# A change to a kernel

A Trainium2 kernel in raw Bass. Each change is traced through the code before it is run; then its result is given, and at the end why.

## The inputs

From the reference program:

~~~python
D_MODEL = 1024
BATCH = 1
SEQ = 512
DEPTH = 2
HEAD_DIM = 64
N_EVEN = (DEPTH + 1) // 2
N_ODD = DEPTH // 2
NORM_EPS = 1e-6
D_FF = ((8 * D_MODEL // 3 + 255) // 256) * 256
POOL_WINDOWS = (2, 4, 8, 16)
POOL_GROUPS = len(POOL_WINDOWS)
POOL_WIDTH = D_MODEL // 4
POOL_GC = POOL_WIDTH // POOL_GROUPS
ATTN_Q_HEADS = (3 * D_MODEL // 4) // HEAD_DIM
ATTN_KV_HEADS = ATTN_Q_HEADS // 3
GQA_GROUP = ATTN_Q_HEADS // ATTN_KV_HEADS
WINDOW = 128
ATTN_BLOCK = 128
ROPE_THETA = 10000.0
EVEN_IN = POOL_WIDTH + (ATTN_Q_HEADS + 2 * ATTN_KV_HEADS) * HEAD_DIM
EVEN_MIX = POOL_WIDTH + ATTN_Q_HEADS * HEAD_DIM
CONV_CH = D_MODEL // 2
CONV_K = 31
SSM_INNER = D_MODEL
SSM_HEAD_DIM = 64
SSM_HEADS = SSM_INNER // SSM_HEAD_DIM
SSM_GROUPS = 4
SSM_STATE = 128
SSM_CONV = 4
SSM_CHUNK = 128
SSM_XBC = SSM_INNER + 2 * SSM_GROUPS * SSM_STATE
ODD_IN = 2 * CONV_CH + SSM_INNER + SSM_XBC + 2 * SSM_HEADS
ODD_MIX = CONV_CH + SSM_INNER
GRID_W = 64
Q_BLOCK = 128
EPS = 1e-6
def setup_inputs(seed=0):
    out = dict(first_inputs(seed))
    for name, value in second_inputs(seed + 1).items():
        if name != "x":
            out[name + "_2"] = value
    return out
def setup_inputs(seed=0):
    import zlib
    import numpy as np
    out = dict(_drawn_inputs(seed))
    spreads = {}
    factors = {'ev_sink': 8.0,
     'cv_ln_b': 4.383,
     'ssm_conv_b': 2.782,
     'q_norm_g_2': 7.412,
     'k_norm_g_2': 7.501,
     'q_a_norm_g_2': 5.779}
    for name, (base, spread) in spreads.items():
        noise = np.random.default_rng([zlib.crc32(name.encode()), seed]).standard_normal(out[name].shape)
        drawn = base * np.exp(spread * noise) if base else spread * noise
        out[name] = jnp.asarray(drawn.astype(out[name].dtype))
    for name, factor in factors.items():
        out[name] = (out[name] * factor).astype(out[name].dtype)
    return out
~~~

## The kernel

This version passes the check below. Parts that the changes do not touch are left out, as marked.

~~~python
from contextlib import ExitStack
import concourse.bass as bass
import numpy as np
from concourse import mybir
P = 128
S = 512
D = 1024
KD = D // P
F = 2816
NF = F // P
EPS = 1e-6
RING = 6
# ... lines 13 to 18 left out
PIECE = 256
# ... lines 20 to 23 left out
ACCS = 5
STAT, SPREAD = 5, 6
# ... lines 26 to 29 left out
HD = 64
# ... lines 31 to 36 left out
EVEN_ORDER += [("val", 0), ("rot", 9), ("val", 1), ("turn", 0), ("turn", 1)]
CONV_K, CONV_T = 31, 4
SSM_K = 4
# ... lines 40 to 46 stand in the diff
ALU = mybir.AluOpType
ACT = mybir.ActivationFunctionType
F32 = mybir.dt.float32
F32R = mybir.dt.float32r
class Counts:
# ... lines 52 to 56 left out
        self.squares = 0
        self.norms = 0
        self.xr = 0
        self.xn = 0
        self.units = 0
# ... lines 62 to 64 left out
    def at(self, name):
        return self.marks.get(name, 0)
    def copy(self):
        k = Counts()
        k.blocks, k.tiles, k.hidden, k.sums, k.squares = self.blocks, self.tiles, self.hidden, self.sums, self.squares
        k.norms, k.xr, k.xn, k.units, k.heads = self.norms, self.xr, self.xn, self.units, self.heads
        k.rounded = self.rounded
        k.marks = dict(self.marks)
        return k
    def add(self, name, n):
        self.marks[name] = self.at(name) + n
class Chain:
    def __init__(self, eng, sem):
        self.eng, self.sem, self.n = eng, sem, 0
# ... lines 79 to 82 left out
    def link(self, ins):
        self.eng.wait_ge(self.sem, self.step(ins))
def build(nc, t, stop=99):
    with ExitStack() as ctx:
        def sb(name, shape, dt=F32):
            return ctx.enter_context(nc.sbuf_tensor(name, shape, dt))
        def sem(name):
            return ctx.enter_context(nc.semaphore(name))
        def over(under, *tensors):
            with ExitStack() as same:
# ... lines 93 to 99 stand in the diff
        w_lo = sb("w_lo", [P, RING, 1024], F32R)
        w_hi = sb("w_hi", [P, RING, 1024], F32R)
        ident = sb("ident", [P, P])
        meancol = sb("meancol", [P, 6])
        gains = sb("gains", [P, 20, KD])
        stat = sb("stat", [P, 2, 48])
# ... lines 106 to 111 stand in the diff
        sig, h = work[:, 0:2, :], work[:, 2:4, :]
        pbuf = work[:].rearrange("p (g a) s -> p g a s", a=2)
        raw = work[:, 2:6, :]
# ... lines 115 to 121 left out
        odd_fixed = [("o_tab", [P, 2 + 2 * P], F32), ("o_small", [P, 234], F32), ("o_a", [32, 2], F32),
                     ("o_r", [32, S], F32), ("o_dt", [P, 4, 32], F32), ("o_nr", [P, 4, 32], F32),
# ... lines 124 to 135 stand in the diff
        tab2 = [("b_tab", [P, 4 * S + 2 * P], F32), ("b_small", [P, 24], F32)]
        head2 = [("c_hi", [P, QR + KR, S], F32R), ("c_lo", [P, QR + KR, S], F32R)]
        mid2 = [("b_qk", [P, RAWS, S], F32), ("b_va", [P, S], F32), ("b_rot", [P, P], F32), ("gap2", [P, 2 * S - P], F32)]
        b_tab, b_small, c_hi, c_lo, b_qk, b_va, b_rot, _, b_qn, b_qr, b_kn, b_kr, b_vb = over(
# ... lines 140 to 147 left out
        hh = sb("hh", [P, NF, S], F32R)
        hl = sb("hl", [P, NF, S], F32R)
        with ExitStack() as same:
            scores = [same.enter_context(nc.psum_tensor(f"scores{i}", [P, 2, S], F32)) for i in range(2)]
        bank = [ctx.enter_context(nc.psum_tensor(f"bank{i}", [P, S], F32)) for i in range(8)]
# ... lines 153 to 155 left out
        w_rounded, w_rest = sem("w_rounded"), sem("w_rest")
        blocks_done, acc_drained = sem("blocks_done"), sem("acc_drained")
# ... lines 158 to 160 left out
        x_ready, x_squared = sem("x_ready"), sem("x_squared")
        squares_added, c_added = sem("squares_added"), sem("c_added")
        squares_summed, std_ready = sem("squares_summed"), sem("std_ready")
        h_ready = sem("h_ready")
        rstd_ready, spread_ready = sem("rstd_ready"), sem("spread_ready")
        xn_ready, xh_ready, xl_ready = sem("xn_ready"), sem("xh_ready"), sem("xl_ready")
# ... lines 167 to 170 left out
        pooled, pool_rounded, pool_split = sem("pooled"), sem("pool_rounded"), sem("pool_split")
        scores_ready, rowmax_ready, probs_ready = sem("scores_ready"), sem("rowmax_ready"), sem("probs_ready")
        sums_inverted, probs_scaled = sem("sums_inverted"), sem("probs_scaled")
        turned_a, turned_b, copied_a, copied_b = sem("turned_a"), sem("turned_b"), sem("copied_a"), sem("copied_b")
        attended, head_rounded, head_split = sem("attended"), sem("head_rounded"), sem("head_split")
        a_ready, glu_done, xbc_done, z_done = sem("a_ready"), sem("glu_done"), sem("xbc_done"), sem("z_done")
        xbc_convolved, conv_tap, conv_added, conv_product = (
            sem(n) for n in ("xbc_convolved", "conv_tap", "conv_added", "conv_product"))
# ... lines 179 to 185 stand in the diff
        scanned, pair_read, gated = sem("scanned"), sem("pair_read"), sem("gated")
        up_done, rstd2_ready, cn_ready = sem("up_done"), sem("rstd2_ready"), sem("cn_ready")
        gate_ready, merged, merged_rounded, merged_split = (sem(n) for n in ("gate_ready", "merged", "merged_rounded", "merged_split"))
        block = ctx.enter_context(nc.Block())
        def block_done(g):
            return g + 1
        def acc_free(n):
            return n + 1
        def drained(n):
            return ACCS + n + 1
        widths = []
        rounded = [0]
        def half(h):
# ... lines 199 to 218 left out
        def three(pe, out, slot, k, hi, lo, first, last):
            wh, wl = w_hi[:, slot, k * P:(k + 1) * P], w_lo[:, slot, k * P:(k + 1) * P]
            pe.matmul(out, wh, hi, start=first, stop=False)
            pe.matmul(out, wh, lo, start=False, stop=False)
            return pe.matmul(out, wl, hi, start=False, stop=last)
# ... lines 224 to 227 left out
        def sum_squares(pe, src, first, mean=0, to=STAT):
            for n in range(4):
                mm = pe.matmul(bank[to][:, n:n + 1], src[:, n * P:(n + 1) * P], meancol[:, mean:mean + 1],
                               start=first and n == 0, stop=True, skip_group_check=True)
            mm.then_inc(squares_summed, 1)
        def spread(pe, c, to=SPREAD):
            pe.wait_ge(rstd_ready, c.norms + 1)
            for n in range(4):
                mm = pe.transpose(bank[to][:, n * P:(n + 1) * P], stat[:, 1, n:n + 1].to_broadcast([P, P]), ident[:])
            mm.then_inc(spread_ready, 1)
        def std(act, c, n, source=STAT):
            act.wait_ge(squares_summed, c.squares + n)
            act.activation(stat[:, 0, 0:4], bank[source][:, 0:4], ACT.Sqrt, bias=EPS).then_inc(std_ready, 1)
# ... lines 241 to 363 left out
        def pre_act(act, e, gain, first, y=None, short=False):
# ... lines 365 to 436 left out
        def pre_end(c, first):
# ... lines 438 to 440 left out
            c.norms += 1
            c.add("std", 1)
            c.add("sq", 2 * KD)
# ... lines 444 to 468 stand in the diff
                    scaled(k + 1)
                dve.wait_ge(xh_ready, c.xn + k + 1)
                dve.tensor_tensor(xl[:, k, :], tmp[:, k % 2, :], xh[:, k, :].bitcast(F32), ALU.subtract)\
                   .then_inc(xl_ready, 1)
            dve.wait_ge(xl_ready, c.xn + KD)
# ... lines 474 to 481 stand in the diff
        def y_act(act, c, m, y):
            act.wait_ge(sum_used, c.sums + m + 1)
            act.wait_ge(acc_drained, drained(c.tiles + m))
            act.activation(sq[:, m % 2, :], y[:, m, :], ACT.Square).then_inc(y_squared, 1)
# ... lines 486 to 493 left out
        def y_sum(dve, c, m):
            dve.wait_ge(y_squared, c.at("ysq") + m + 1)
            dve.wait_ge(sum_used, 2 + c.sums + m)
            dve.tensor_tensor(sqsum[:], sqsum[:], sq[:, m % 2, :], ALU.add).then_inc(sum_used, 1)
# ... lines 498 to 563 left out
        def stream_sp(sp, g, arr, n, at=None, then=None):
# ... lines 565 to 568 left out
        def stream_pool(pool, g, n):
            for j in range(n):
                rest_block(pool, g + j)
        def xs_of(hi, lo, n, first=0):
# ... lines 573 to 582 left out
        def y_begin(dve, ch):
            ch.link(dve.memset(sqsum[:], 0.0))
        def out_pe(pe, c, e, parts, first=0):
# ... lines 586 to 589 left out
        def out_act(act, c, nblk, g0, y, done=0):
            load_sqrt(act)
            for m in range(KD - 1):
                for b in range(nblk):
                    if nblk * m + b >= done:
# ... lines 595 to 603 stand in the diff
        def attend_pe(pe, c, units, turned, fill):
# ... lines 605 to 659 left out
                        ch.link(dve.scalar_tensor_tensor(out=r[:, 2:4], in0=r[:, 0:2], scalar=-u["scale"], in1=u["nsink"],
                                                         op0=ALU.mult, op1=ALU.min))
# ... lines 662 to 666 left out
                        dve.tensor_scalar(r[:, 2:4], r[:, 0:2], -u["scale"], None, ALU.mult).then_inc(rowmax_ready, 1)
# ... lines 668 to 823 left out
        def even_dve(dve, ch, c):
# ... lines 825 to 888 left out
            dve.wait_ge(acc_drained, drained(c.tiles + len(EVEN_ORDER) - 1))
            dve.wait_ge(rotated, 8)
            attend_dve(dve, ch, c, even_units(), even_turned)
            k = c.copy()
            k.tiles += len(EVEN_ORDER)
            out_dve(dve, ch, k, 1, c.blocks + 12, y)
# ... lines 895 to 908 stand in the diff
                sp.wait_ge(blocks_done, block_done(c.blocks - 1))
                sp.dma_start(o_tab[:], t["tab_odd"]).then_inc(odd_loaded, 16)
                sp.dma_start(o_small[:], t["od_small"]).then_inc(odd_loaded, 16)
# ... lines 912 to 916 left out
        def odd_pool(pool, c):
# ... lines 918 to 923 left out
            for q, j in enumerate(TAPS[1:]):
# ... lines 925 to 927 left out
                ch.link(pool.tensor_tensor(o_cv[:, 3, a:b], o_cv[:, 3, a:b], o_product[:, q % 2, a + d:b + d], ALU.add))
                if loaded < ODD_LINS:
# ... lines 930 to 947 stand in the diff
            return o_small[:, CW + i * CONV_K + j:CW + i * CONV_K + j + 1]
        def conv(eng, i, j, out):
            d = j - CONV_K // 2
# ... lines 951 to 954 left out
            return eng.scalar_tensor_tensor(out=out[:, a:b], in0=o_g[:, i, a + d:b + d], scalar=w,
                                            in1=out[:, a:b], op0=ALU.mult, op1=ALU.add)
        def odd_end(c):
# ... lines 958 to 972 stand in the diff
            rows = work[0:32, 2, :]
            for at, (kind, n) in enumerate(ORDER_ODD):
                tile = c.tiles + at
                out = bank[tile % ACCS]
                if kind == "lin":
                    if n >= FIRST:
# ... lines 979 to 984 stand in the diff
                    if kind == "tb":
                        mm = pe.matmul(out[0:32, tok], o_dt[:, q, :], ident[:], start=True, stop=True)
                    else:
# ... lines 988 to 1080 stand in the diff
        def odd_act(act, c):
            act.wait_ge(odd_loaded, 32)
            act.activation(o_a[:, 0:1], o_small[0:32, ALOG:ALOG + 1], ACT.Exp).then_inc(a_ready, 1)
            B, T = c.blocks, c.tiles
            def product(q):
                if q >= 2:
                    act.wait_ge(conv_tap, q)
# ... lines 1088 to 1093 stand in the diff
                i = n - 2 * CONV_T
                if 0 <= i < 16:
                    act.wait_ge(xbc_drained, i + 1)
                    act.activation(tile, work[:, 2 + i % 2, :], ACT.Identity, bias=o_small[:, SB + i:SB + i + 1],
                                   scale=o_small[:, SW + i * SSM_K + 2:SW + i * SSM_K + 3]).then_inc(xbc_begun, 1)
                if n:
                    round_ahead(act, B + n)
# ... lines 1101 to 1107 stand in the diff
                    act.activation(work[:, i % 2, :], work[:, i % 2, :], ACT.Sigmoid).then_inc(glu_done, 1)
                elif 2 * CONV_T <= n < 2 * CONV_T + 16:
                    i = n - 2 * CONV_T
                    dst = (o_x[:, i, :] if i < 8 else o_b[:, i - 8, :] if i < 12 else o_c[:, i - 12, :])
                    act.wait_ge(xbc_convolved, i + 1)
# ... lines 1113 to 1137 stand in the diff
            round_ahead(act, B + LAST)
            for s, (head, st) in enumerate(ssm_units()):
                act.wait_ge(decays_spread, s + 1)
                if s >= WEIGHTS:
# ... lines 1142 to 1169 stand in the diff
                act.activation(xh[:, j, :], tmp[:, j % 2, :], ACT.Copy).then_inc(xh_ready, 1)
            k.tiles = T + len(ORDER_ODD)
            out_act(act, k, 2, B + LAST, o_y, 1)
        def odd_dve(dve, ch, c):
# ... lines 1174 to 1184 left out
            def tap():
# ... lines 1186 to 1190 left out
                ins = conv(dve, i, j, bank[DWC + i][:])
                if j == TAPS[-1]:
                    ins.then_inc(conv_made, 1)
                else:
                    last[i] = ch.step(ins)
            A, Bq, C, Dq = (work[0:32, q, :] for q in (2, 3, 4, 5))
# ... lines 1197 to 1202 stand in the diff
                    dve.wait_ge(acc_drained, drained(T + at))
                    dve.scalar_tensor_tensor(out=o_bt, in0=o_at, scalar=-1.0, in1=o_at, op0=ALU.mult, op1=ALU.min).then_inc(dt_arg, 1)
                    continue
                if kind == "tb":
                    dve.wait_ge(side_done, side + 2)
                    dve.tensor_scalar(Bq, src[0:32, :], o_a[:, 1:2], None, ALU.mult).then_inc(acc_drained, 1)
# ... lines 1209 to 1241 left out
                if n < 2 * CONV_T + 16:
# ... lines 1243 to 1254 left out
                    for j, (a, b, d) in ((0, (2, S, -2)), (1, (1, S, -1)), (3, (0, S - 1, 1))):
# ... lines 1256 to 1258 left out
                        ins = dve.scalar_tensor_tensor(out=o[:, a:b], in0=src[:, a + d:b + d], scalar=w(j), in1=o[:, a:b],
# ... lines 1260 to 1262 left out
                        else:
                            ins.then_inc(xbc_convolved, 1)
                elif n == 2 * CONV_T + 16:
                    dve.wait_ge(xbc_done, 16)
                    dve.sem_inc(acc_drained, 2)
                    dve.tensor_tensor(A, src[0:32, :], factor[0:32, :], ALU.mult).then_inc(acc_drained, 1)
                    dve.wait_ge(acc_drained, drained(T + at))
                    dve.tensor_scalar(A, A, o_small[0:32, DTB:DTB + 1], None, ALU.add).then_inc(dt_arg, 1)
# ... lines 1271 to 1277 stand in the diff
                    ch.link(dve.tensor_scalar(o_ct, o_bt, 2.0, None, ALU.add))
# ... lines 1279 to 1288 left out
                    dve.tensor_scalar(o_at, steps, 1e-38, None, ALU.max).then_inc(steps_ready, 1)
# ... lines 1290 to 1351 stand in the diff
        CQ, KV, GK, GQ = 0, 1, 2, 3
# ... lines 1353 to 1791 left out
        for kind, _ in PHASES:
# ... lines 1793 to 1944 left out
def rotation(n, width, first=0):
# ... lines 1946 to 1954 left out
        half = dim // 2
# ... lines 1956 to 1980 left out
        half = slice(g % 2 * HD, g % 2 * HD + HD)
# ... lines 1982 to 2006 left out
    ins, ups, kvs, gates, outs, smalls, fup, fdown = ([] for _ in range(8))
# ... lines 2008 to 2042 left out
~~~

## The check

Each version is built for the chip and then run in the instruction-level simulator with its race detector on. The run must end, and the outputs must be finite and agree with the reference within bounds. A version can fail by a data race, a semaphore race, a deadlock, NaN or inf, wrong values, a read of memory that it has not written, or a refusal by the build. The simulator fills memory that was never written with NaN and refuses most reads of bytes that still belong to an earlier tile.

## Change 1, to the kernel above

~~~diff
--- before.py
+++ after.py
@@ -40,7 +40,7 @@
 SH, SG, SN = 16, 4, 128
 ODD_LINS = 2 * CONV_T + 16 + 1 + 8
 LOG_TERMS = 7
-WEIGHTS, SCAN = 6, 3
+WEIGHTS, LAG = 10, 6
 QR, KR = 3, 2
 RAWS = 5
 QK = 96
@@ -93,7 +93,7 @@
                 return [same.enter_context(nc.sbuf_tensor(name, shape, dt)) for name, shape, dt in tensors]
         x = sb("x", [P, KD, S])
         y, = over("xh", ("y", [P, KD, S], F32))
-        o_xt, o_e = over("xh, xl", ("o_xt", [P, 4, D], F32), ("o_e", [P, WEIGHTS, 640], F32))
+        o_e, = over("xh, xl", ("o_e", [P, WEIGHTS, 640], F32))
         xh = sb("xh", [P, KD, S], F32R)
         xl = sb("xl", [P, KD, S], F32R)
         w_raw, = over("w_lo", ("w_raw", [P, RING, 1024], F32))
@@ -106,6 +106,7 @@
         red = sb("red", [P, 4, 12])
         sqsum = sb("sqsum", [P, S])
         tmp = sb("tmp", [P, 2, S])
+        g_lo, = over("work", ("g_lo", [P, CONV_T, S], F32R))
         work = sb("work", [P, KD, S])
         sq = work[:, 6:8, :]
         factor = sqsum[:]
@@ -124,12 +125,12 @@
                      ("o_mask", [P, 2, P], BF16), ("identb", [P, P], BF16), ("o_r3", [96, S], BF16), ("o_part", [32, S], BF16),
                      ("o_pick", [96, 32], BF16), ("o_x", [P, KD, S], F32), ("o_b", [P, SG, S], F32),
                      ("o_c", [P, SG, S], F32)]
-        o_tab, o_small, o_a, o_r, o_dt, o_nr, o_mask, identb, o_r3, o_part, o_pick, o_x, o_b, o_c, g_hi, g_lo, o_z, o_g, o_cv = over(
-            "hh", *odd_fixed, ("g_hi", [P, CONV_T, S], F32R), ("g_lo", [P, CONV_T, S], F32R),
-            ("o_z", [P, KD, S], F32), ("o_g", [P, CONV_T, S], F32), ("o_cv", [P, CONV_T, S], F32))
-        o_cb0, _, o_y = over("hh", *[(n + "_", s, d) for n, s, d in odd_fixed], ("o_cb0", [P, 4, 640], F32),
-                             ("gap1", [P, 2 * CONV_T * S - 4 * 640], F32), ("o_y", [P, KD, S], F32))[-3:]
-        o_cb = [o_cb0[:], work[:, 0:5, :].rearrange("p a b -> p (a b)").rearrange("p (s c) -> p s c", c=640)]
+        o_tab, o_small, o_a, o_r, o_dt, o_nr, o_mask, identb, o_r3, o_part, o_pick, o_x, o_b, o_c, o_xt, o_z, o_g, o_cv = over(
+            "hh", *odd_fixed, ("o_xt", [P, 4, D], F32), ("o_z", [P, KD, S], F32), ("o_g", [P, CONV_T, S], F32),
+            ("o_cv", [P, CONV_T, S], F32))
+        y_lo, _, z_hi, g_hi = over("hh", *[(n + "_", s, d) for n, s, d in odd_fixed[:-2]], ("y_lo", [P, 2, SG, S], F32R),
+                                   ("gap1", [P, 4, D], F32), ("z_hi", [P, KD, S], F32R), ("g_hi", [P, CONV_T, S], F32R))[-4:]
+        o_y = over("hh", *[(n + "__", s, d) for n, s, d in odd_fixed], ("gap1_", [P, 4, D], F32), ("o_y", [P, KD, S], F32))[-1]
         o_at, o_bt, o_ct, o_kt = (work[:, 6, q * P:(q + 1) * P] for q in range(4))
         o_ln = work[:, 7, 0:P]
         o_sum, o_product = sqsum[:], tmp[:]
@@ -179,7 +180,9 @@
         dt_arg, dt_exp, dt_log, steps_ready = sem("dt_arg"), sem("dt_exp"), sem("dt_log"), sem("steps_ready")
         parts_ready = sem("parts_ready")
         centered, normed, g_silu, g_rounded, g_split = (sem(n) for n in ("centered", "normed", "g_silu", "g_rounded", "g_split"))
-        cb_summed, cb_copied = sem("cb_summed"), sem("cb_copied")
+        cb_summed, mean_ready = sem("cb_summed"), sem("mean_ready")
+        turns_done, x_turned = sem("turns_done"), sem("x_turned")
+        conv_squared, y_summed, y_rounded, y_split = (sem(n) for n in ("conv_squared", "y_summed", "y_rounded", "y_split"))
         xbc_drained, xbc_begun, g_made = sem("xbc_drained"), sem("xbc_begun"), sem("g_made")
         conv_made, conv_copied = sem("conv_made"), sem("conv_copied")
         decays_spread, exps_ready, weighted = sem("decays_spread"), sem("exps_ready"), sem("weighted")
@@ -444,25 +447,26 @@
             c.add("xadd", 1)
             c.squares += 1
             c.xn += 2 * KD
-        def square(act, c, k, src):
-            if k >= 2:
-                act.wait_ge(squares_added, c.at("added") + max(1, k - 2))
-            act.activation(sq[:, k % 2, :], src[:, k, :], ACT.Square).then_inc(x_squared, 1)
-        def add_squares(pool, c, n=KD):
-            for k in range(1, n):
-                pool.wait_ge(x_squared, c.at("sq") + k + 1)
-                if k >= 2:
-                    pool.wait_ge(squares_added, c.at("added") + k - 1)
-                pool.tensor_tensor(sqsum[:], sq[:, 0, :] if k == 1 else sqsum[:], sq[:, k % 2, :], ALU.add)\
-                    .then_inc(squares_added, 1)
-        def norm_dve(dve, c, src, gain):
+        def squares_pool(pool, ch, src, n, ready, done):
+            for k in range(n):
+                pool.wait_ge(*ready(k))
+                if k == 0:
+                    ch.link(pool.tensor_tensor(sqsum[:], src[:, k, :], src[:, k, :], ALU.mult))
+                else:
+                    ch.link(pool.tensor_tensor(sq[:, k % 2, :], src[:, k, :], src[:, k, :], ALU.mult))
+                    ins = pool.tensor_tensor(sqsum[:], sqsum[:], sq[:, k % 2, :], ALU.add)
+                    if k < n - 1:
+                        ch.link(ins)
+                    else:
+                        ins.then_inc(done, 1)
+        def norm_dve(dve, c, src, gain, to):
             rstd(dve, c)
             def scaled(k):
                 if k >= 2:
                     dve.wait_ge(xl_ready, c.xn + k - 1)
                 dve.scalar_tensor_tensor(
                     out=tmp[:, k % 2, :], in0=src[:, k, :], scalar=gain(k),
-                    in1=bank[SPREAD][:], op0=ALU.mult, op1=ALU.mult).then_inc(xn_ready, 1)
+                    in1=bank[to][:], op0=ALU.mult, op1=ALU.mult).then_inc(xn_ready, 1)
             scaled(0)
             for k in range(KD):
                 if k + 1 < KD:
@@ -474,8 +478,6 @@
         def norm_end(c):
             c.norms += 1
             c.add("std", 1)
-            c.add("sq", KD)
-            c.add("added", KD - 1)
             c.squares += 1
             c.xn += KD
             c.add("xnr", KD)
@@ -595,9 +597,10 @@
                         round_to(act, min(g0 + nblk * m + b + AHEAD + 1, g0 + nblk * (KD - 1) + RING))
                 y_act(act, c, m, y)
             tail_act(act, c, g0 + nblk * KD - 1, nblk)
-        def out_dve(dve, ch, c, nblk, g0, y):
-            y_begin(dve, ch)
-            for m in range(KD - 1):
+        def out_dve(dve, ch, c, nblk, g0, y, first=0):
+            if first == 0:
+                y_begin(dve, ch)
+            for m in range(first, KD - 1):
                 dve.wait_ge(blocks_done, block_done(g0 + nblk * m + nblk - 1))
                 dve.tensor_copy(y[:, m, :], bank[(c.tiles + m) % ACCS][:]).then_inc(acc_drained, 1)
                 y_sum(dve, c, m)
@@ -895,14 +898,14 @@
         SIGN, BACK, MASK_F, MASK_B = 0, 1, 2, 2 + P
         CW, CB_, LG, LB, SW, SB, DS, NG, DTB, ALOG = 0, 124, 128, 132, 136, 200, 216, 224, 232, 233
         LAST = 2 * CONV_T + 25
-        MEAN_AT, VAR_AT = 24, 40
-        TURNS = {s: [(q, half)] for half, first in ((0, 0), (1, 12)) for q, s in enumerate(range(first, first + 4))}
-        GROUPS = {first + q: (grp, q) for grp, first in enumerate((0, 8, 18, 34)) for q in range(4)}
-        Y_SQUARES = {s: j for j, s in enumerate((44, 47, 50, 53, 56, 61))}
-        ORDER_ODD = [("lin", n) for n in range(2 * CONV_T + 18)] + [("ta", 0)] + [("lin", 2 * CONV_T + q) for q in (18, 19)]
-        ORDER_ODD += [("tb", 0)] + [("lin", 2 * CONV_T + q) for q in (20, 21)] + [("tc", 0)]
-        ORDER_ODD += [("lin", 2 * CONV_T + q) for q in (22, 23, 24)]
+        MEAN_K, VAR_AT, SPREAD_K = 3, 36, 11
+        ORDER_ODD = [("lin", n) for n in range(2 * CONV_T + 17)]
+        for _q in range(8):
+            ORDER_ODD += [("turn", _q), ("lin", 2 * CONV_T + 17 + _q)] + ([("ta", 0)] if _q == 0 else [])
+            if _q in (4, 6):
+                ORDER_ODD += [("tb" if _q == 4 else "tc", 0)]
         CONV_AT = 2 * CONV_T + 1
+        TWICE = LAST - 6
         DWC = 5
         def odd_sp(sp, c):
             def tables():
@@ -930,18 +933,16 @@
                     rest_block(pool, c.blocks + loaded)
                     loaded += 1
             stream_pool(pool, c.blocks + loaded, ODD_LINS - loaded)
-            stream_pool(pool, g, RING)
             pool.wait_ge(acc_drained, drained(c.tiles + len(ORDER_ODD) - 1))
             for i in range(1, CONV_T):
                 pool.wait_ge(conv_copied, min(i + 1, CONV_T - 1))
                 if i > 1:
                     pool.wait_ge(conv_added, i - 1)
                 pool.tensor_tensor(o_sum, o_cv[:, 0, :] if i == 1 else o_sum, o_cv[:, i, :], ALU.add).then_inc(conv_added, 1)
-            add_squares(pool, c, CONV_T)
-            k = c.copy()
-            k.add("sq", CONV_T)
-            k.add("added", CONV_T - 1)
-            add_squares(pool, k)
+            stream_pool(pool, g, RING)
+            squares_pool(pool, ch, o_cv, CONV_T, lambda i: (centered, i + 1), conv_squared)
+            pool.wait_ge(squares_summed, c.squares + 1)
+            squares_pool(pool, ch, o_x, KD, lambda j: (gated, j + 1), y_summed)
             stream_pool(pool, g + RING, 2 * KD - RING)
         TAPS = [CONV_K // 2] + [j for j in range(CONV_K) if j != CONV_K // 2]
         def tap_weight(i, j):
@@ -958,15 +959,16 @@
             c.blocks += ODD_LINS + 2 * KD
             c.tiles += len(ORDER_ODD)
             c.add("side", 3)
-            c.norms += 2
+            c.norms += 1
             c.add("std", 1)
-            c.squares += 2
-            c.add("sq", CONV_T)
-            c.add("added", CONV_T - 1)
+            c.squares += 1
             norm_end(c)
             out_end(c)
         def ssm_units():
-            return [(2 * pair + side, st) for pair in range(SH // 2) for st in range(4) for side in range(2)]
+            return [(4 * grp + head, st) for grp in range(SG) for st in range(4) for head in range(4)]
+        def scan_banks(T):
+            free = [(T + i) % ACCS for i in range(ACCS)]
+            return free[0:2], (free[2], free[4]), ((5, 6), (7, free[3]))
         def odd_pe(pe, c, e):
             k = c.copy()
             k.blocks += FIRST
@@ -979,6 +981,13 @@
                         project(pe, k, tile, [xs_of(xh, xl, KD)])
                     continue
                 pe.wait_ge(acc_drained, acc_free(tile))
+                if kind == "turn":
+                    half, q = divmod(n, 4)
+                    pe.wait_ge(xbc_done, 4 * half + 4)
+                    for j in range(4):
+                        mm = pe.transpose(out[:, j * P:(j + 1) * P], o_x[:, 4 * half + j, q * P:(q + 1) * P], ident[:])
+                    mm.then_inc(turns_done, 1)
+                    continue
                 pe.wait_ge(*{"ta": (dt_arg, 1), "tb": (steps_ready, 1), "tc": (steps_ready, 2)}[kind])
                 for q in range(4):
                     tok = slice(q * P, (q + 1) * P)
@@ -988,93 +997,98 @@
                         mm = pe.transpose(out[:, q * 32:(q + 1) * 32], rows[:, tok] if kind == "ta" else o_r[:, tok], ident[0:32, 0:32])
                 mm.then_inc(side_done, 1)
             T = c.tiles + len(ORDER_ODD)
-            pe.wait_ge(acc_drained, drained(T - 1))
+            cb, outs, decays = scan_banks(T)
+            pe.wait_ge(acc_drained, drained(T - 2))
             pe.wait_ge(parts_ready, 1)
             units = ssm_units()
             n = len(units)
-            staged = 0
-            def stage():
-                if staged >= 2:
-                    pe.wait_ge(cb_copied, staged - 1)
-                return bank[staged % 2]
-            for s in range(n + SCAN + 1):
+            def group(u):
+                grp, st = divmod(u, 4)
+                if u >= 2:
+                    pe.wait_ge(weighted, 2 * (u - 1))
+                if u == MEAN_K:
+                    pe.wait_ge(centered, CONV_T)
+                elif u == SPREAD_K:
+                    pe.wait_ge(normed, CONV_T)
+                pe.matmul(bank[cb[u % 2]][:], o_b[:, grp, st * P:(st + 1) * P], o_c[:, grp, :], start=True, stop=True).then_inc(cb_summed, 1)
+            def scan(p, half):
+                head, st = units[2 * p]
+                out, wide = bank[outs[head // 2 % 2]], S - st * P
+                if half == 0:
+                    pe.wait_ge(weighted, p + 1)
+                    if st == 0 and head >= 4:
+                        pe.wait_ge(pair_read, head // 2 - 1)
+                    if p == 1:
+                        pe.wait_ge(acc_drained, drained(T - 1))
+                for side in range(2):
+                    ex, cols = o_e[:, (2 * p + side) % WEIGHTS, :], slice((head + side) * HD, (head + side + 1) * HD)
+                    rows = slice(side * HD, (side + 1) * HD)
+                    if half == 0:
+                        pe.matmul(out[rows, st * P:S], o_xt[:, st, cols], ex[:, 0:wide], start=st == 0, stop=False, skip_group_check=True)
+                    else:
+                        pe.matmul(out[rows, 0:(st + 1) * P], o_xt[:, st, cols], ex[:, wide:640], start=False, stop=st == 3,
+                                  skip_group_check=True).then_inc(scanned, 1)
+            group(0)
+            for s in range(n + LAG):
                 if s < 2:
-                    pe.wait_ge(conv_copied, 1 if s == 0 else CONV_T - 1)
-                if s in GROUPS:
-                    if s > VAR_AT:
-                        pe.wait_ge(normed, CONV_T)
-                    elif s > MEAN_AT:
-                        pe.wait_ge(centered, CONV_T)
-                    grp, st = GROUPS[s]
-                    pe.matmul(stage()[:], o_b[:, grp, st * P:(st + 1) * P], o_c[:, grp, :], start=True, stop=True).then_inc(cb_summed, 1)
-                    staged += 1
-                for q, half in TURNS.get(s, ()):
-                    out = stage()
-                    for j in range(4):
-                        mm = pe.transpose(out[:, j * P:(j + 1) * P], o_x[:, 4 * half + j, q * P:(q + 1) * P], ident[:])
-                    mm.then_inc(cb_summed, 1)
-                    staged += 1
-                if s == MEAN_AT:
-                    pe.wait_ge(conv_added, CONV_T - 1)
-                    pe.wait_ge(cb_copied, staged)
-                    sum_squares(pe, o_sum, True, 1, 0)
-                elif s == MEAN_AT + 2:
-                    spread(pe, k, 1)
-                    k.norms += 1
-                elif s == VAR_AT:
-                    pe.wait_ge(squares_added, c.at("added") + CONV_T - 1)
-                    pe.wait_ge(cb_copied, staged)
-                    sum_squares(pe, sqsum, True, 1, 0)
-                elif s == VAR_AT + 3:
-                    spread(pe, k, 1)
-                    k.norms += 1
+                    pe.wait_ge(conv_copied, 2 if s == 0 else CONV_T - 1)
+                u, late = divmod(s + 1, 4)
+                if late == 0 and u < n // 4:
+                    if u == MEAN_K:
+                        pe.wait_ge(conv_added, CONV_T - 1)
+                        pe.wait_ge(weighted, 2 * (u - 1))
+                        pe.matmul(bank[cb[u % 2]][:], meancol[:, 1:2].to_broadcast([P, P]), o_sum, start=True, stop=True)                          .then_inc(mean_ready, 1)
+                    elif u == SPREAD_K:
+                        pe.wait_ge(weighted, 2 * (u - 1))
+                        spread(pe, k, cb[u % 2])
+                        k.norms += 1
+                    else:
+                        group(u)
+                elif late == 2 and u in (MEAN_K, SPREAD_K):
+                    group(u)
                 if s < n:
                     head, st = units[s]
                     if s >= 2:
                         pe.wait_ge(exps_ready, s - 1)
+                    if s == VAR_AT:
+                        pe.wait_ge(conv_squared, 1)
+                        sum_squares(pe, sqsum, True, 1, decays[s % 2][0])
                     for d, (lo, hi, mask) in enumerate(((st * P, S, o_mask[:, 0, :]), (0, (st + 1) * P, o_mask[:, 1, :]))):
                         row = d * SH + head
-                        out = bank[4 + 2 * (s % 2) + d]
+                        out = bank[decays[s % 2][d]]
                         pe.matmul(out[:, lo:hi], o_pick[:, row:row + 1].to_broadcast([96, P]), o_r3[:, lo:hi],
                                   start=True, stop=True)
                         mm = pe.matmul(out[:, st * P:(st + 1) * P], identb[:], mask, start=False, stop=True,
                                        skip_group_check=True)
                     mm.then_inc(decays_spread, 1)
-                if s > SCAN and s % 2 == 0:
-                    pair, st = units[s - SCAN][0] // 2, units[s - SCAN][1]
-                    pe.wait_ge(weighted, (s - SCAN + 1) // 2)
-                    if st == 0 and pair >= 2:
-                        pe.wait_ge(pair_read, pair - 1)
-                    out, wide = bank[2 + pair % 2], S - st * P
-                    for side in range(2):
-                        ex, cols = o_e[:, (s - SCAN - 1 + side) % WEIGHTS, :], slice((2 * pair + side) * HD, (2 * pair + side + 1) * HD)
-                        pe.matmul(out[side * HD:(side + 1) * HD, st * P:S], o_xt[:, st, cols], ex[:, 0:wide], start=st == 0,
-                                  stop=False, skip_group_check=True)
-                    for side in range(2):
-                        ex, cols = o_e[:, (s - SCAN - 1 + side) % WEIGHTS, :], slice((2 * pair + side) * HD, (2 * pair + side + 1) * HD)
-                        pe.matmul(out[side * HD:(side + 1) * HD, 0:(st + 1) * P], o_xt[:, st, cols], ex[:, wide:640], start=False,
-                                  stop=st == 3, skip_group_check=True).then_inc(scanned, 1)
-            k.add("added", CONV_T - 1)
+                if s >= LAG:
+                    scan(*divmod(s - LAG, 2))
             B = c.blocks + ODD_LINS
+            first = [bank[(T + m) % ACCS][:] for m in range(2)]
+            second = [bank[7][:], bank[6][:]]
+            def y_part(j, m):
+                b, at = divmod(CONV_T + j, 8)
+                three(pe, first[m], (B + 2 * m + b) % RING, at, z_hi[:, j, :], y_lo[:, j % 2, j // 2, :], j == 0, j == KD - 1)
+            pe.wait_ge(w_rest, B + 4)
+            for js in ((0, 1, 2, 3), (4, 5)):
+                pe.wait_ge(y_split, js[-1] + 1)
+                for m in range(2):
+                    for j in js:
+                        y_part(j, m)
+            pe.wait_ge(y_summed, 1)
+            sum_squares(pe, sqsum, True)
+            for j in (6, 7):
+                pe.wait_ge(y_split, j + 1)
+                for m in range(2):
+                    y_part(j, m)
             for m in range(2):
-                pe.wait_ge(acc_drained, acc_free(T + m))
-            pe.wait_ge(w_rest, B + 4)
-            for k4 in range(CONV_T):
-                pe.wait_ge(g_split, k4 + 1)
-                if k4 == 2:
-                    pe.wait_ge(squares_added, k.at("added") + KD - 1)
-                    sum_squares(pe, sqsum, True)
-                for m in range(2):
-                    three(pe, bank[(T + m) % ACCS][:], (B + 2 * m) % RING, k4, g_hi[:, k4, :], g_lo[:, k4, :], k4 == 0, False)
-            spread(pe, k)
-            for k8 in range(KD):
-                pe.wait_ge(xl_ready, c.xn + k8 + 1)
-                for m in range(2):
-                    b, at = divmod(CONV_T + k8, 8)
-                    mm = three(pe, bank[(T + m) % ACCS][:], (B + 2 * m + b) % RING, at, xh[:, k8, :], xl[:, k8, :],
-                               False, k8 == KD - 1)
-                    if k8 == KD - 1:
-                        mm.then_inc(blocks_done, 2)
+                for q in range(CONV_T):
+                    pe.wait_ge(g_split, q + 1)
+                    mm = three(pe, second[m], (B + 2 * m) % RING, q, g_hi[:, q, :], g_lo[:, q, :], q == 0, q == CONV_T - 1)
+                    if m == 0 and q == 1:
+                        spread(pe, k, STAT)
+                mm.then_inc(blocks_done, 2)
+            pe.wait_ge(xl_ready, c.xn + KD)
             k.blocks, k.tiles = B + 4, T + 2
             (gh, gl), (yh, yl) = xs_of(g_hi, g_lo, CONV_T), xs_of(xh, xl, 4)
             out_pe(pe, k, e, [(gh + yh, gl + yl), xs_of(xh, xl, 4, 4)], 2)
@@ -1088,6 +1102,10 @@
                 act.activation(o_product[:, q % 2, :], o_g[:, 3, :], ACT.Copy, scale=tap_weight(3, TAPS[q + 1]))\
                    .then_inc(conv_product, 1)
             for at, (kind, n) in enumerate(ORDER_ODD):
+                if kind == "turn":
+                    half, q = divmod(n, 4)
+                    act.wait_ge(turns_done, n + 1)
+                    act.activation(o_xt[:, q, half * S:(half + 1) * S], bank[(T + at) % ACCS][:], ACT.Copy).then_inc(x_turned, 1)
                 if kind != "lin":
                     continue
                 tile = bank[(T + at) % ACCS][:]
@@ -1101,7 +1119,8 @@
                 if n >= CONV_AT:
                     if n == CONV_AT:
                         act.wait_ge(g_made, 1)
-                    product(n - CONV_AT)
+                    for q in range(2 if n >= TWICE else 1):
+                        product(n - CONV_AT + max(0, n - TWICE) + q)
                 if n < 2 * CONV_T and n % 2 == 1:
                     i = n // 2
                     act.wait_ge(acc_drained, drained(T + n))
@@ -1113,25 +1132,32 @@
                     act.activation(dst, tile, ACT.Silu).then_inc(xbc_done, 1)
                 elif n > 2 * CONV_T + 16:
                     i = n - 2 * CONV_T - 17
+                    if i == KD - 1:
+                        continue
                     act.wait_ge(acc_drained, drained(T + at))
                     act.activation(o_z[:, i, :], o_z[:, i, :], ACT.Silu).then_inc(z_done, 1)
                     if i == 1:
                         act.wait_ge(dt_arg, 2)
                         act.activation(o_bt, o_bt, ACT.Exp).then_inc(dt_exp, 1)
-                    elif i == 3:
+                    elif i == 4:
                         act.wait_ge(steps_ready, 1)
                         act.activation(o_ln, o_at, ACT.Ln).then_inc(dt_log, 1)
             k, y_k = c.copy(), c.copy()
-            k.squares += 2
-            y_k.squares += 2
-            y_k.add("sq", CONV_T)
-            y_k.add("added", CONV_T - 1)
+            y_k.squares += 1
             y_k.add("std", 1)
-            def square_y(j):
+            decays = scan_banks(T + len(ORDER_ODD))[2]
+            def round_y(j):
                 act.wait_ge(gated, j + 1)
-                square(act, y_k, j, o_x)
-            for q in range(LAST - CONV_AT, CONV_K - 1):
-                product(q)
+                act.activation(z_hi[:, j, :], o_x[:, j, :], ACT.Copy, scale=o_small[:, NG + j:NG + j + 1]).then_inc(y_rounded, 1)
+            def gate_g(i):
+                act.wait_ge(normed, i + 1)
+                if i >= 2:
+                    act.wait_ge(g_split, i - 1)
+                act.activation(tmp[:, i % 2, :], o_cv[:, i, :], ACT.Silu, bias=o_small[:, LB + i:LB + i + 1],
+                               scale=o_small[:, LG + i:LG + i + 1]).then_inc(g_silu, 1)
+                act.wait_ge(g_silu, i + 1)
+                act.activation(g_hi[:, i, :], tmp[:, i % 2, :], ACT.Copy).then_inc(g_rounded, 1)
+            act.activation(red[:, 0, 11:12], meancol[:, 0:1], ACT.Exp)
             for i in range(CONV_T - 1):
                 act.wait_ge(conv_made, i + 1)
                 act.activation(o_cv[:, i, :], bank[DWC + i][:], ACT.Copy).then_inc(conv_copied, 1)
@@ -1142,28 +1168,22 @@
                     act.wait_ge(scanned, s - WEIGHTS + 1)
                 wide = S - st * P
                 e = o_e[:, s % WEIGHTS, :]
-                act.activation(e[:, 0:wide], bank[4 + 2 * (s % 2)][:, st * P:S], ACT.Exp, bias=o_nr[:, st, head:head + 1])
-                act.activation(e[:, wide:640], bank[5 + 2 * (s % 2)][:, 0:(st + 1) * P], ACT.Exp,
+                act.activation(e[:, 0:wide], bank[decays[s % 2][0]][:, st * P:S], ACT.Exp, bias=o_nr[:, st, head:head + 1])
+                act.activation(e[:, wide:640], bank[decays[s % 2][1]][:, 0:(st + 1) * P], ACT.Exp,
                                bias=o_nr[:, st, SH + head:SH + head + 1]).then_inc(exps_ready, 1)
-                if s == MEAN_AT + 6:
-                    for i in range(CONV_T):
-                        act.wait_ge(centered, i + 1)
-                        square(act, c, i, o_cv)
-                elif s == VAR_AT + 1:
-                    std(act, c, 2, 0)
-                if s in Y_SQUARES:
-                    square_y(Y_SQUARES[s])
-            for i in range(CONV_T):
-                if i == 2:
-                    for j in range(len(Y_SQUARES), KD):
-                        square_y(j)
-                act.wait_ge(normed, i + 1)
-                if i >= 2:
-                    act.wait_ge(g_split, i - 1)
-                act.activation(tmp[:, i % 2, :], o_cv[:, i, :], ACT.Silu, bias=o_small[:, LB + i:LB + i + 1],
-                               scale=o_small[:, LG + i:LG + i + 1]).then_inc(g_silu, 1)
-                act.wait_ge(g_silu, i + 1)
-                act.activation(g_hi[:, i, :], tmp[:, i % 2, :], ACT.Copy).then_inc(g_rounded, 1)
+                if s == VAR_AT:
+                    std(act, c, 1, decays[s % 2][0])
+                for j in range(KD - 2):
+                    if s == 16 * (j // 2) + 27 + 2 * (j % 2):
+                        round_y(j)
+            act.wait_ge(acc_drained, drained(T + len(ORDER_ODD) - 1))
+            act.activation(o_z[:, KD - 1, :], o_z[:, KD - 1, :], ACT.Silu).then_inc(z_done, 1)
+            gate_g(0)
+            round_y(6)
+            gate_g(1)
+            round_y(7)
+            gate_g(2)
+            gate_g(3)
             std(act, y_k, 1)
             for j in range(KD):
                 act.wait_ge(xn_ready, c.at("xnr") + j + 1)
@@ -1197,6 +1217,10 @@
             side = c.at("side")
             for at, (kind, n) in enumerate(ORDER_ODD):
                 src = bank[(T + at) % ACCS]
+                if kind == "turn":
+                    dve.wait_ge(x_turned, n + 1)
+                    dve.sem_inc(acc_drained, 1)
+                    continue
                 if kind == "ta":
                     dve.wait_ge(side_done, side + 1)
                     dve.tensor_copy(o_at, src[:, 0:P]).then_inc(acc_drained, 1)
@@ -1271,7 +1295,7 @@
                 else:
                     i = n - 2 * CONV_T - 17
                     dve.tensor_tensor(o_z[:, i, :], src[:], factor, ALU.mult).then_inc(acc_drained, 1)
-                    for _ in range((6, 4, 2, 2, 5, 6, 6, 6)[i]):
+                    for _ in range((6, 6, 0, 4, 2, 4, 7, 8)[i]):
                         tap()
                 if n == 2 * CONV_T + 19:
                     dve.wait_ge(dt_exp, 1)
@@ -1290,62 +1314,73 @@
             while taps:
                 tap()
             k = c.copy()
-            T2, staged = T + len(ORDER_ODD), 0
-            dve.wait_ge(z_done, KD)
+            T2 = T + len(ORDER_ODD)
+            cb, outs, _ = scan_banks(T2)
             units = ssm_units()
             n = len(units)
-            for s in range(n + SCAN + 1):
-                if s == MEAN_AT + 1:
-                    dve.wait_ge(squares_summed, c.squares + 1)
-                    dve.tensor_copy(stat[:, 1, 0:4], bank[0][:, 0:4]).then_inc(rstd_ready, 1)
-                elif s in (MEAN_AT + 4, MEAN_AT + 5):
-                    dve.wait_ge(spread_ready, c.norms + 1)
-                    for i in (0, 1) if s == MEAN_AT + 4 else (2, 3):
-                        dve.tensor_tensor(o_cv[:, i, :], o_cv[:, i, :], bank[1][:], ALU.subtract).then_inc(centered, 1)
-                elif s == VAR_AT + 2:
+            def gate_y(j):
+                if j in (0, KD - 1):
+                    dve.wait_ge(z_done, KD - 1 if j == 0 else KD)
+                dve.wait_ge(scanned, 16 * (j // 2) + 14 + 2 * (j % 2))
+                dve.scalar_tensor_tensor(out=o_x[:, j, :], in0=o_x[:, j, :], scalar=o_small[:, DS + j:DS + j + 1],
+                                         in1=bank[outs[j % 2]][:], op0=ALU.mult, op1=ALU.add).then_inc(pair_read, 1)
+                dve.wait_ge(pair_read, j + 1)
+                dve.tensor_tensor(o_x[:, j, :], o_x[:, j, :], o_z[:, j, :], ALU.mult).then_inc(gated, 1)
+            def split_y(j):
+                dve.wait_ge(y_rounded, j + 1)
+                dve.scalar_tensor_tensor(out=y_lo[:, j % 2, j // 2, :], in0=o_x[:, j, :], scalar=o_small[:, NG + j:NG + j + 1],
+                                         in1=z_hi[:, j, :].bitcast(F32), op0=ALU.mult, op1=ALU.subtract).then_inc(y_split, 1)
+            for s in range(1, n + LAG + 2, 2):
+                if s < n:
+                    head, st = units[s]
+                    u, wide = s // 4, S - st * P
+                    dve.wait_ge(cb_summed, u + 1)
+                    dve.wait_ge(exps_ready, s + 1)
+                    both = o_e[:, s % WEIGHTS - 1:s % WEIGHTS + 1, :]
+                    for part, cols in ((slice(0, wide), slice(st * P, S)), (slice(wide, 640), slice(0, (st + 1) * P))):
+                        e, size = both[:, :, part], part.stop - part.start
+                        ins = dve.tensor_tensor(e, e, bank[cb[u % 2]][:, cols].unsqueeze(1).broadcast_to([P, 2, size]), ALU.mult)
+                    ins.then_inc(weighted, 1)
+                if s == 4 * MEAN_K - 1:
+                    dve.wait_ge(mean_ready, 1)
+                    for i in range(CONV_T):
+                        dve.tensor_tensor(o_cv[:, i, :], o_cv[:, i, :], bank[cb[MEAN_K % 2]][:], ALU.subtract).then_inc(centered, 1)
+                elif s == VAR_AT + 3:
                     dve.wait_ge(std_ready, c.at("std") + 1)
                     dve.reciprocal(stat[:, 1, 0:4], stat[:, 0, 0:4]).then_inc(rstd_ready, 1)
-                elif s in (VAR_AT + 4, VAR_AT + 5):
-                    dve.wait_ge(spread_ready, c.norms + 2)
+                elif s == 4 * SPREAD_K - 1:
+                    dve.wait_ge(spread_ready, c.norms + 1)
                     dve.wait_ge(centered, CONV_T)
-                    for i in (0, 1) if s == VAR_AT + 4 else (2, 3):
-                        dve.tensor_tensor(o_cv[:, i, :], o_cv[:, i, :], bank[1][:], ALU.mult).then_inc(normed, 1)
-                if s in GROUPS:
-                    grp, st = GROUPS[s]
-                    wide = S - st * P
-                    dve.wait_ge(cb_summed, staged + 1)
-                    ch.link(dve.tensor_copy(o_cb[grp % 2][:, st, 0:wide], bank[staged % 2][:, st * P:S]))
-                    dve.tensor_copy(o_cb[grp % 2][:, st, wide:640], bank[staged % 2][:, 0:(st + 1) * P]).then_inc(cb_copied, 1)
-                    staged += 1
-                for q, half in TURNS.get(s, ()):
-                    dve.wait_ge(cb_summed, staged + 1)
-                    dve.tensor_copy(o_xt[:, q, half * S:(half + 1) * S], bank[staged % 2][:]).then_inc(cb_copied, 1)
-                    staged += 1
-                if s < n and s % 2:
-                    head, st = units[s]
-                    dve.wait_ge(cb_copied, staged)
-                    dve.wait_ge(exps_ready, s + 1)
-                    e = o_e[:, s % WEIGHTS - 1:s % WEIGHTS + 1, :]
-                    dve.tensor_tensor(e, e, o_cb[head // 4 % 2][:, st, :].unsqueeze(1).broadcast_to([P, 2, 640]), ALU.mult)\
-                       .then_inc(weighted, 1)
-                if s > SCAN and (s - SCAN - 1) % 8 == 7:
-                    j = (s - SCAN - 1) // 8
-                    dve.wait_ge(scanned, s - SCAN)
-                    dve.scalar_tensor_tensor(out=o_x[:, j, :], in0=o_x[:, j, :], scalar=o_small[:, DS + j:DS + j + 1],
-                                             in1=bank[2 + j % 2][:], op0=ALU.mult, op1=ALU.add).then_inc(pair_read, 1)
-                    dve.wait_ge(pair_read, j + 1)
-                    dve.tensor_tensor(o_x[:, j, :], o_x[:, j, :], o_z[:, j, :], ALU.mult).then_inc(gated, 1)
-            for i in range(CONV_T):
+                    for i in range(CONV_T):
+                        dve.tensor_tensor(o_cv[:, i, :], o_cv[:, i, :], bank[cb[SPREAD_K % 2]][:], ALU.mult).then_inc(normed, 1)
+                for j in range(KD):
+                    if s == 16 * (j // 2) + 13 + LAG + 2 * (j % 2):
+                        gate_y(j)
+                    if s == 16 * (j // 2) + 31 + 2 * (j % 2) and j < KD - 2:
+                        split_y(j)
+            def split_g(i):
                 dve.wait_ge(g_rounded, i + 1)
-                dve.tensor_tensor(g_lo[:, i, :], tmp[:, i % 2, :], g_hi[:, i, :].bitcast(F32), ALU.subtract)\
-                   .then_inc(g_split, 1)
+                dve.tensor_tensor(g_lo[:, i, :], tmp[:, i % 2, :], g_hi[:, i, :].bitcast(F32), ALU.subtract).then_inc(g_split, 1)
+            split_g(0)
+            split_y(6)
+            split_g(1)
+            split_y(7)
+            split_g(2)
+            split_g(3)
             dve.wait_ge(g_split, CONV_T)
             dve.wait_ge(gated, KD)
-            k.norms += 2
+            k.norms += 1
             k.add("std", 1)
-            norm_dve(dve, k, o_x, lambda j: o_small[:, NG + j:NG + j + 1])
+            norm_dve(dve, k, o_x, lambda j: o_small[:, NG + j:NG + j + 1], STAT)
             k.tiles = T2
-            out_dve(dve, ch, k, 2, B + LAST, o_y)
+            y_begin(dve, ch)
+            dve.wait_ge(blocks_done, block_done(B + LAST + 3))
+            for m in range(2):
+                ch.link(dve.tensor_copy(tmp[:, m, :], bank[STAT][:]))
+                ch.link(dve.tensor_tensor(tmp[:, m, :], tmp[:, m, :], bank[(T2 + m) % ACCS][:], ALU.mult))
+                dve.tensor_tensor(o_y[:, m, :], tmp[:, m, :], bank[7 - m][:], ALU.add).then_inc(acc_drained, 1)
+                y_sum(dve, k, m)
+            out_dve(dve, ch, k, 2, B + LAST, o_y, 2)
         COS_A, SIN_A, COS_B, SIN_B, ROT_A, ROT_B = 0, S, 2 * S, 3 * S, 4 * S, 4 * S + P
         NORMS2 = [("cq", i) for i in range(QR)] + [("kv", i) for i in range(KR)] + [("qk", i) for i in (4, 0, 1, 2, 3)]
         LINS2 = NORMS2 + [("kr", 0), ("va", 0)]
~~~

### Trace

1. Hunks in diff order.
 - Constants: `WEIGHTS, LAG = 10, 6`. `o_e` alone lies over xh/xl; `g_lo` goes over `work`; `o_xt` goes into the hh region; `y_lo`, `z_hi`, `g_hi` alias o_b/o_c, o_z, o_g; `o_y` aliases o_z.
 - New semaphores: mean_ready, turns_done, x_turned, conv_squared, y_summed, y_rounded, y_split.
 - `squares_pool` replaces `square`/`add_squares`; `norm_dve` takes `to`; `out_dve` takes `first`.
 - ORDER_ODD gains eight "turn" tiles; `ssm_units` goes by groups of four heads; `scan_banks` assigns banks.
 - PE: `group`, `scan`, mean and variance inside the unit loop, and a split output product. ACT: turn copies, doubled products, `round_y`, `gate_g`, and `std` inside the loop. DVE: sem_inc for turns, weights taken straight from PSUM, `gate_y`, `split_y`, and a combining epilogue.

2. Space. `o_e` is 10*640*4 = 25600 bytes over 32768. In hh, o_xt (16 KiB), o_z (16), o_g (8) and o_cv (8) make 48 KiB, as did g_hi, g_lo, o_z, o_g, o_cv. `y_lo` is 16384 bytes, exactly o_b plus o_c. No growth.

3. Aliases. Does `split_y(0)` destroy o_b[:,0] too early? It runs at s=31 after `y_rounded`, which follows `gated`, which follows `scanned` 14. PE issued group 0's products (u=0..3) before those scans. Closed. `round_y(j)` writes z_hi over o_z[j] only after `gated` j+1, the last read of it. `o_y` m=0,1 is written after `blocks_done`, which PE raises after its last `y_part`. g_hi replaces o_g after `normed`, which follows the whole convolution. g_lo takes work 0:4, while `sq` is 6:8.

4. Turns. There are 25+8+8+3 = 44 tiles. Four fp32 transposes fill one 2 KiB bank; ACT copies it to o_xt and raises `x_turned`; DVE then does `sem_inc(acc_drained, 1)`. Could that increment overtake the preceding z tile's increment? ACT waits `acc_drained, drained(T + at)` for that z tile before the next turn's copy, so x_turned n+1 implies it. After "ta" an explicit wait stands. The code after the "tb"/"tc" increments is left out. Scans read o_xt after `drained(T - 2)`, which includes turn 7.

5. Products and taps. n=9..26 gives q=0..17; n=27 gives 18,19; n=32 gives 28,29: thirty in all, CONV_K-1. The taps 6+6+0+4+2+4+7+8 = 37 equal the old total of 37. Pool's block count before the taps is left out, so the doubled pace against weight rounding cannot be traced fully.

6. Scan banks. cb are free[0], free[1]; outs are free[2], free[4]; decays are (5,6),(7,free[3]). free[4] is the last z tile's bank, and `p == 1` waits `drained(T - 1)`. Banks 5,6 wait conv_copied 2 at s=0, and bank 7 waits 3 at s=1. `group(u)` waits weighted 2(u-1), so both pairs of u-2 have been read. For head 4 the scan waits pair_read 1.

7. Does LAG 6 against WEIGHTS 10 deadlock? Exp s waits scanned s-9; that unit is scanned by PE trip s-4 or s-3, before decays s. `gate_y(0)` at s=19 waits scanned 14, made in PE trip 19; PE trip 22 waits pair_read 1. The cycle does not form. At the end `gate_y(7)` waits z_done 8, raised by ACT after its loop, whose exps need no gate beyond pair 5.

8. Mean. At s=11 PE waits weighted 4 and writes cb[1]; DVE subtracts after mean_ready and raises `centered`; `group(3)` at s=13 waits `centered` 4. Pool overwrites sqsum only after `centered` 1, so after the mean matmul. Spread at s=43 and group 11 at s=45 follow the same pattern with `normed`.

9. Variance. At s=36 PE waits `exps_ready` 35, so unit 34's bank 5 is free, then `sum_squares(pe, sqsum, True, 1, decays[s % 2][0])` writes bank 5 columns 0:4. Unit 36 has st=1, so its decay matmul writes columns 128:512 of bank 5 and leaves the sums' bytes alone. By bytes this holds.

10. When may PE touch bank 5 again? ACT issues for s=36: exp from bank 5, exp from bank 6 `.then_inc(exps_ready, 1)` making 37, then `std(act, c, 1, decays[s % 2][0])`, which reads bank 5 columns 0:4. PE at s=38 uses `decays[0][0]`, again bank 5, after `pe.wait_ge(exps_ready, s - 1)`, that is 37. The count 37 comes from the exp, before std. Another wait between? In trip 37, s+1=38 gives u=9, late=2, not MEAN_K or SPREAD_K; `scan(15, 1)` has no wait. In trip 38 late is 3. The wait that covers std is `rstd_ready` in `spread`, at s=43. So trip 38's matmul into bank 5 columns 128:512 and std's read of bank 5 columns 0:4 are unordered.

11. Is disjointness enough? The columns differ but the bank and the partitions are the same. The Trainium skill's PSUM page says a TensorE write and a ScalarE read of one bank and quadrant at once raise a collision, disjoint columns included, and that guarding goes by bank, not address. Sqrt also needs another table set than Exp, a load of about 1.3 µs, so std comes late, while PE is already released. The removed version kept the sums in bank 0, which had no later write before `spread`'s rstd wait.

12. Epilogue. sum_squares goes to bank 5 after all exps; std reads it, and `spread(pe, k, STAT)` waits rstd_ready first. `second` uses banks 7 and 6. squares_summed rises twice and `odd_end` adds 1 plus norm_end's 1; norms and std balance likewise. blocks_done rises 2+2, matching DVE's wait on B+LAST+3. tmp is free when the combine starts, since norm_dve ended on xl_ready.

13. Weighing. Aliases, counts and the scan pipeline close on printed waits. What stays open is step 10: std's read of bank 5 and trip 38's write have no order. The bytes are disjoint, so values would survive if only bytes are compared; by bank it is a conflict. The forecast is a PSUM bank conflict, with real doubt about whether the detector sees it.

Verdict before the run: it fails with a data race (chance of passing: 45 in 100).

### Result

The version failed with a data race.

~~~text
PsumBankConflict: PSUM bank conflict (core 0): PE WRITE(bank5) and the earlier Activation READ(bank5) both use PSUM bank 5, partitions 0-31, and nothing orders them: the earlier instruction is Activation instruction #889 and engine PE is only synchronized with Activation instructions through #888.
Prior Instruction I-25207 : ACT Activation wait:S[squares_summed]>=14 out=[dt.float32@stat_set:[[96, 128], [1, 4]]] in=[dt.float32@bank5_set:[[512, 128], [1, 4]], 0.000001, 1, 0] func=ActivationFunctionType.Sqrt  update:S[std_ready]++1
Current Instruction I-12638 :  PE Matmult wait:S[exps_ready]>=37 out=[dt.float32@bank5_set+128:[[512, 128], [1, 384]]] in=[dt.bfloat16@o_r3_set+128:[[512, 96], [1, 384]], dt.bfloat16@o_pick_set+10:[[32, 96], [0, 128]]] start_tensor_calc=True stop_tensor_calc=True tile_size=(128, 128) tile_position=(0, 0) 
~~~

## Trying a fix

Step 10 of the trace names it: Activation #889 is std's Sqrt reading bank5, one past #888, the exp that makes exps_ready 37, on which PE's write at bank5_set+128 waits. The repair is to make trip 38 wait for std_ready.

~~~diff
--- before.py
+++ after.py
@@ -1051,4 +1051,6 @@
                     if s >= 2:
                         pe.wait_ge(exps_ready, s - 1)
+                    if s == VAR_AT + 2:
+                        pe.wait_ge(std_ready, c.at("std") + 1)
                     if s == VAR_AT:
                         pe.wait_ge(conv_squared, 1)
~~~

The wait uses the count that DVE already uses before its reciprocal, so bank 5 stays untouched until the Sqrt has read it. ACT needs only trip 36's sums and decays to get there, so no cycle forms. The next std needs a later squares_summed from PE and cannot race this wait. The remaining risk is a second fault in the gating, the split output product or left-out lines, which the run had not reached. Chance of passing: 70 in 100.

The patched version passed the check.

The patched version passed, so the added wait closed the reported conflict and no second fault showed; it was not run on a chip. The patch cures the fault and gives up the overlap of the Sqrt with trip 38's decay matmuls, bank 6's included. The forecast's "ACT needs only trip 36's sums and decays" is false: ACT also waits for `scanned` 27, which PE raises in trip 33, so still no cycle forms.

## Why change 1 failed

PSUM accesses of two engines conflict by bank and partitions, a rule in the message and on the Trainium skill's PSUM page. Before the change the sums lay in bank 0, which PE did not write again before `spread`'s `rstd_ready` wait. On a chip, overlapping accesses raise PSUM_COLLISION and can corrupt the read, by that page's measurements; whether these two overlap in a given execution is not run.

The trace in hindsight. Step 10 decided it, and step 11 supplied the bank rule. One sentence of step 10 is false: the first wait that covers std is not `rstd_ready` at s=43 but trip 39's wait for `exps_ready` 38, which comes from unit 37's exp, issued by ACT after std. That wait still stands behind trip 38's write, so the forecast is unchanged. Recounted: unit 38's columns 128:512, `spread` at s=43, the thirty products, the 37 taps and 44 tiles all hold. The result settles the doubt in step 13 whether the check goes by bytes or by bank: it goes by bank. The patched version shows no deadlock or second failure in the pipeline of steps 6 to 8. Step 5 rested partly on left-out Pool lines, and step 4 on the left-out code after the "tb" and "tc" increments.

To carry over. When small statistics move into a PSUM bank that a rotating pipeline reuses, check that the next writer's wait covers the statistics' reader, not only an earlier instruction on the reader's engine. Treat unordered accesses by two engines to disjoint columns of one bank and quadrant as a conflict.
